# A change to a kernel

A Trainium2 kernel in raw Bass for eight cores. Each change is traced through the code before it is run; then its result is given, and at the end why.

## The inputs

From the reference program:

~~~python
D_MODEL = 2048
BATCH = 8
SEQ = 2048
DEPTH = 2
GRID_W = 64
CTX_LEN = 256
N_MIXERS = 2
N_SUB = 3
D_FF = 5632
MACARON = 0.5
LRU_WIDTH = D_MODEL
LRU_HEADS = 16
LRU_BLOCK = LRU_WIDTH // LRU_HEADS
CONV_W = 4
RG_C = 8.0
N_FGROUPS = 8
FGROUP = D_MODEL // N_FGROUPS
N_REC = (DEPTH + 1) // 2
N_FOU = DEPTH // 2
EPS = 1e-6
kernel_name = 'hybrid_rglru_fnet_macaron_dit'
def setup_inputs(seed: int = 0) -> dict:
    key = jax.random.key(seed)
    ks = jax.random.split(key, 20)
    f32 = jnp.float32
    x = jax.random.normal(ks[0], (BATCH, SEQ, D_MODEL), f32)
    c = jax.random.normal(ks[1], (BATCH, D_MODEL), f32)
    ctx = jax.random.normal(ks[2], (BATCH, CTX_LEN, D_MODEL), f32)
    c_ctx = jax.random.normal(ks[3], (D_MODEL,), f32)
    mod_w = jax.random.normal(ks[4], (DEPTH, D_MODEL, 3 * N_SUB * D_MODEL), f32) * (0.5 * D_MODEL ** -0.5)
    mod_b = jax.random.normal(ks[5], (DEPTH, 3 * N_SUB * D_MODEL), f32) * 0.01
    norm_g = 1.0 + 0.01 * jax.random.normal(ks[6], (DEPTH, 2 * N_SUB, D_MODEL), f32)
    ffn_w_in = jax.random.normal(ks[7], (DEPTH, 2, D_MODEL, 2 * D_FF), f32) * D_MODEL ** -0.5
    ffn_w_out = jax.random.normal(ks[8], (DEPTH, 2, D_FF, D_MODEL), f32) * D_FF ** -0.5
    rec_w_in = jax.random.normal(ks[9], (N_REC, D_MODEL, 2 * LRU_WIDTH), f32) * D_MODEL ** -0.5
    rec_conv_w = jax.random.normal(ks[10], (N_REC, CONV_W, LRU_WIDTH), f32) * CONV_W ** -0.5
    rec_conv_b = jax.random.normal(ks[11], (N_REC, LRU_WIDTH), f32) * 0.01
    rec_gate_w = jax.random.normal(ks[12], (N_REC, 2, 2, LRU_HEADS, LRU_BLOCK, LRU_BLOCK), f32) * LRU_BLOCK ** -0.5
    rec_gate_b = jax.random.normal(ks[13], (N_REC, 2, 2, LRU_WIDTH), f32) * 0.01
    a_target = jax.random.uniform(ks[14], (N_REC, 2, LRU_WIDTH), f32, minval=0.9, maxval=0.999)
    s = a_target ** (1.0 / RG_C)
    rec_lam = jnp.log(s) - jnp.log1p(-s)
    rec_w_out = jax.random.normal(ks[15], (N_REC, LRU_WIDTH, D_MODEL), f32) * LRU_WIDTH ** -0.5
    fou_w_out = jax.random.normal(ks[16], (N_FOU, D_MODEL, D_MODEL), f32) * D_MODEL ** -0.5
    return {'x': x, 'c': c, 'ctx': ctx, 'c_ctx': c_ctx, 'mod_w': mod_w, 'mod_b': mod_b,
            'norm_g': norm_g, 'ffn_w_in': ffn_w_in, 'ffn_w_out': ffn_w_out,
            'rec_w_in': rec_w_in, 'rec_conv_w': rec_conv_w, 'rec_conv_b': rec_conv_b,
            'rec_gate_w': rec_gate_w, 'rec_gate_b': rec_gate_b, 'rec_lam': rec_lam,
            'rec_w_out': rec_w_out, 'fou_w_out': fou_w_out}
~~~

## The kernel

This version passes the check below. Parts that the changes do not touch are left out, as marked.

~~~python
import math
from contextlib import ExitStack
import numpy as np
import ml_dtypes
import concourse.bass as bass
import concourse.mybir as mybir
from concourse.bass_utils import run_bass_kernel_spmd
F32 = mybir.dt.float32
BF16 = mybir.dt.bfloat16
AF = mybir.ActivationFunctionType
ALU = mybir.AluOpType
D = 2048
KC = 16
SEQ = 2048
TT = 512
NT = 4
CTX = 256
DFF = 5632
JC = 44
EPS = 1e-6
# ... lines 21 to 27 stand in the diff
        self.name = name
        self.w = None
        self.r = []
class Sched:
    def __init__(self, nc):
        self.nc = nc
        self.es = ExitStack()
        self.eng = {"pe": nc.tensor, "act": nc.scalar, "dve": nc.vector,
                    "pool": nc.gpsimd, "sp": nc.sync}
# ... lines 37 to 41 left out
        self.sb_off = SB_BASE
        self.sb_top = SB_LIMIT
# ... lines 44 to 49 left out
    def sbuf(self, name, shape, dtype):
        esz = 2 if dtype == BF16 else 4
        nbytes = int(np.prod(shape[1:])) * esz
        nbytes = (nbytes + 63) // 64 * 64
        self.uid += 1
        t = self.nc.alloc_sbuf_tensor_at(f"{name}_{self.uid}", list(shape), dtype, offset=self.sb_off)
        self.sb_off += nbytes
        assert self.sb_off <= self.sb_top, (name, self.sb_off, self.sb_top)
        return t
    def alias(self, name, shape, dtype, offset):
        self.uid += 1
        return self.nc.alloc_sbuf_tensor_at(f"{name}_{self.uid}", list(shape), dtype, offset=offset)
# ... lines 62 to 77 left out
        self.sb_off = m
# ... lines 79 to 101 left out
    def op(self, stream, fn, reads=(), writes=()):
        self._deps(stream, reads, writes)
        ins = fn(self.eng[stream])
        key = "E_" + stream
        self.cnt[key] += 1
        ins.then_inc(self.sems[key], 1)
        ev = (key, self.cnt[key])
        self._commit(ev, reads, writes)
        return ev
    def dma(self, stream, dsem, fn, reads=(), writes=()):
        self._deps(stream, reads, writes)
        key = "D_" + dsem
        sem = self._sem(key)
        inss = fn(self.eng[stream])
        if not isinstance(inss, (list, tuple)):
            inss = [inss]
        for ins in inss:
            ins.then_inc(sem, 16)
            self.cnt[key] += 16
        ev = (key, self.cnt[key])
        self._commit(ev, reads, writes)
        return ev
# ... lines 124 to 135 left out
class Ring:
    def __init__(self, S, name, n, shape, dtype):
        self.name = name
        self.n = n
        self.bufs, self.offs = [], []
        for i in range(n):
            self.offs.append(S.sb_off)
            self.bufs.append(S.sbuf(f"{name}{i}", shape, dtype))
        self.res = [Res(f"{name}{i}") for i in range(n)]
        self.i = 0
    def next(self):
        k = self.i % self.n
        self.i += 1
        return self.bufs[k], self.res[k], f"{self.name}{k}"
def mm_group(e, out, pairs):
    n = len(pairs)
    ins = None
    for i, (l, r) in enumerate(pairs):
        ins = e.matmul(out, l, r, start=(i == 0), stop=(i == n - 1))
    return ins
def build(nsub=6):
    nc = bass.Bass("TRN2", target_bir_lowering=False)
    dt_in = lambda name, shape, dt=F32: nc.dram_tensor(name, list(shape), dt, kind="ExternalInput").ap()
# ... lines 159 to 174 left out
    xs = nc.dram_tensor("xs", [KC, 128, SEQ], F32, kind="Internal").ap()
# ... lines 176 to 180 left out
    wpm = nc.dram_tensor("wpm", [KC, 128, 8, 2, 128], BF16, kind="Internal").ap()
    rsd = nc.dram_tensor("rsd", [NT + 1, 128, TT], F32, kind="Internal").ap()
    ysd = nc.dram_tensor("ysd", [KC, 128, TT], F32, kind="Internal").ap()
    S = Sched(nc)
    PA = S.es.enter_context(nc.psum_tensor("PA", [128, 2048], F32))
    PB = S.es.enter_context(nc.psum_tensor("PB", [128, 2048], F32))
    rPA = [Res(f"pa{i}") for i in range(4)]
    rPB = [Res(f"pb{i}") for i in range(4)]
    bank = lambda P, b, n=512: P[:, b * 512:b * 512 + n]
    def dres(name, ntile):
        return [[Res(f"{name}{t}_{m}") for m in range(KC)] for t in range(ntile)]
    r_xT, r_xs, r_out = dres("xT", NT), dres("xs", NT), dres("out", NT)
    r_ctxT, r_ctxs = dres("ctxT", 1), dres("ctxs", 1)
    r_zs = [Res(f"zs{c}") for c in range(KC)]
    r_rsd = [Res(f"rsd{t}") for t in range(NT + 1)]
    vecs = S.sbuf("vecs", [128, NV], F32)
# ... lines 197 to 202 stand in the diff
    coef = S.sbuf("coef", [128, 64], F32)
    r_vecs, r_mods, r_der, r_const, r_scb, r_coef = Res(), [Res(), Res()], Res(), Res(), Res(), Res()
# ... lines 205 to 210 stand in the diff
        return vecs[:, base + idx:base + idx + 1]
    def modcol(l, q, kc, which):
        i = (q * 16 + kc) * 2 + which
        return mods[l][:, i:i + 1]
    def modvec(l, q, which):
        t = mods[l]
        a = t[:, 0:1]
        return bass.AP(a.tensor, a.offset + q * 32 + which, [list(a.ap[0]), [2, 16]])
    def dercol(l, s, which, kind, kc):
        i = ((l * 3 + s) * 2 + which) * 32 + kind * 16 + kc
        return der[:, i:i + 1]
    def adaln_evac(l, a, b):
        n = b - a
        for which in range(2):
            def ev(e, which=which):
                t = mods[l][:, 0:1]
                o = bass.AP(t.tensor, t.offset + 2 * a + which, [list(t.ap[0]), [2, n]])
                p = PB[:, 1536:1537]
                pi = bass.AP(p.tensor, p.offset + 2 * a + which, [list(p.ap[0]), [2, n]])
                return e.tensor_tensor(out=o, in0=pi, in1=vecs[:, V_MODB + l * 144 + a:V_MODB + l * 144 + b],
                                       op=ALU.add)
            S.op("dve", ev, reads=[r_modps, r_vecs], writes=[r_mods[l]])
    def der_scale(l, s):
        q0 = 3 * s
        for which in range(2):
            def da(e, which=which):
                i0 = ((l * 3 + s) * 2 + which) * 32
                return e.scalar_tensor_tensor(
                    out=der[:, i0:i0 + 16], in0=modvec(l, q0 + 1, which), scalar=1.0,
                    in1=vecs[:, V_NG + (l * 6 + 2 * s) * 16:V_NG + (l * 6 + 2 * s) * 16 + 16],
                    op0=ALU.add, op1=ALU.mult)
            S.op("dve", da, reads=[r_mods[l], r_vecs], writes=[r_der])
    def der_gate(l, s):
        q0 = 3 * s
        gc = 0.5 if s != 1 else 1.0
        for which in range(2):
            def dg(e, which=which):
                i0 = ((l * 3 + s) * 2 + which) * 32 + 16
                return e.scalar_tensor_tensor(
                    out=der[:, i0:i0 + 16], in0=modvec(l, q0 + 2, which), scalar=gc,
# ... lines 251 to 257 left out
        pass
    def alloc_common(W, n_xinA=3):
        W.xy = S.sbuf("xy", [128, KC, TT], F32)
        W.r_xy = [Res(f"xy{m}") for m in range(KC)]
        W.rs = S.sbuf("rs", [128, TT], F32)
        W.r_rs = Res("rs")
        W.rsq = S.sbuf("rsq", [128, TT], F32)
        W.r_rsq = Res("rsq")
# ... lines 266 to 272 stand in the diff
        W.r_hb = [[Res(f"hb{h}_{k}") for k in range(KC)] for h in range(2)]
        W.pre_alt = 0
        if n_xinA > 3:
            W.rs2 = S.sbuf("rs2", [128, TT], F32)
            W.r_rs2 = Res("rs2")
    M_BASE = S.mark()
    WC = Work()
    alloc_common(WC)
    def start(jobs):
# ... lines 282 to 284 left out
        W = WC
        xb1 = S.sbuf("xb1", [128, KC, TT], F32)
        r_xb1 = [Res(f"xb1{m}") for m in range(KC)]
        wm = Ring(S, "wm", 8, [128, 16 * 128], BF16)
        X = [(W.xy, W.r_xy, W.rs, W.r_rs), (xb1, r_xb1, W.rsq, W.r_rsq)]
        seq = [q * 16 + kc for kc in range(KC) for q in range(2)]
        wq = []
        def load(i):
            if i < len(seq):
                buf, rb, dn = wm.next()
                S.dma("pool", dn, lambda e: e.dma_start(out=buf[:], in_=modw[0, seq[i]], max_dma_last_dim=8192), writes=[rb])
                wq.append((buf, rb))
        for i in range(8):
            load(i)
        for p in range(4):
            for h in range(2):
                xt, rx = X[h][0], X[h][1]
                src, r_src, t0, ti = jobs[h][0], jobs[h][1], jobs[h][4], jobs[h][6]
                S.dma("sp", f"x0_{h}{p}", lambda e, xt=xt, src=src, t0=t0, p=p: e.dma_start(
                    out=xt[:, 4 * p:4 * p + 4, :], in_=src[4 * p:4 * p + 4, :, t0:t0 + TT].rearrange("c p t -> p c t")),
                    reads=r_src[ti][4 * p:4 * p + 4], writes=rx[4 * p:4 * p + 4])
        for kc in range(KC):
            for h in range(2):
                xt, rx = X[h][0], X[h][1]
                S.op("act", lambda e, xt=xt, kc=kc, h=h: e.activation(
                    out=W.hb[:, kc, h * TT:(h + 1) * TT], in_=xt[:, kc, :], func=AF.Square), reads=[rx[kc]],
                    writes=[W.r_hb[h][kc]])
        pmb = [(PA, 2, rPA[2]), (PA, 3, rPA[3])] + [(PB, i, rPB[i]) for i in range(4)]
        def mod_mm(kc):
            for q in range(2):
                buf, rb = wq.pop(0)
                P, b, rpm = pmb[kc % 6]
# ... lines 317 to 321 left out
        def mod_ev(kc):
            for q in range(2):
                idx = q * 16 + kc
                P, b, rpm = pmb[kc % 6]
                o = b * 512 + q * 2
                S.op("dve", lambda e, idx=idx, o=o, P=P: e.tensor_scalar(
                    out=mods[0][:, idx * 2:idx * 2 + 2], in0=P[:, o:o + 2],
                    scalar1=vecs[:, V_MODB + idx:V_MODB + idx + 1], scalar2=None, op0=ALU.add),
                    reads=[rpm, r_vecs], writes=[r_mods[0]])
            for which in range(2):
                i0 = which * 32 + kc
                S.op("dve", lambda e, i0=i0, kc=kc, which=which: e.tensor_scalar(
                    out=der[:, i0:i0 + 1], in0=mods[0][:, (16 + kc) * 2 + which:(16 + kc) * 2 + which + 1],
                    scalar1=1.0, scalar2=vecs[:, V_NG + kc:V_NG + kc + 1], op0=ALU.add, op1=ALU.mult),
# ... lines 336 to 338 left out
        for h in range(2):
            rs_, r_rs_ = X[h][2], X[h][3]
            S.op("pe", lambda e, h=h: mm_group(e, bank(PA, h), [(ones[:], W.hb[:, kc, h * TT:(h + 1) * TT])
                                                                for kc in range(KC)]),
                 reads=[r_const] + W.r_hb[h], writes=[rPA[h]])
            S.op("act", lambda e, h=h, rs_=rs_: e.activation(out=rs_[:], in_=bank(PA, h), func=AF.Sqrt, bias=epsb[:],
                                                             scale=1.0 / D), reads=[rPA[h], r_const], writes=[r_rs_])
            S.op("dve", lambda e, rs_=rs_: e.reciprocal(out=rs_[:], in_=rs_[:]), reads=[r_rs_], writes=[r_rs_])
        for kc in range(KC):
            if kc + 2 < KC:
                mod_mm(kc + 2)
            for h in range(2):
                xt, rx, rs_, r_rs_ = X[h]
                S.op("dve", lambda e, xt=xt, rs_=rs_, kc=kc: e.tensor_tensor(
                    out=xt[:, kc, :], in0=xt[:, kc, :], in1=rs_[:], op=ALU.mult), reads=[r_rs_], writes=[rx[kc]])
            mod_ev(kc)
            for h in range(2):
                xt, rx, rs_, r_rs_ = X[h]
                S.op("act", lambda e, xt=xt, kc=kc, h=h: e.activation(
                    out=W.hb[:, kc, h * TT:(h + 1) * TT], in_=xt[:, kc, :], func=AF.Identity, bias=modcol(0, 0, kc, 0),
                    scale=dercol(0, 0, 0, 0, kc)), reads=[rx[kc], r_der, r_mods[0]], writes=[W.r_hb[h][kc]])
# ... lines 360 to 365 stand in the diff
        def load(m):
            xb, rx, dn = W.xin.next()
            S.dma("sp", dn, lambda e: e.dma_start(out=xb[:, :T], in_=src[m, :, t0:t0 + T]),
                  reads=[r_src[m]], writes=[rx])
            loads[m] = (xb, rx, dn)
        def step_r():
            S.op("act", lambda e: e.activation(out=W.rsq[:, :T], in_=bank(PB, sbank, T), func=AF.Sqrt,
                                               bias=epsb[:], scale=1.0 / D),
                 reads=[rPB[sbank], r_const], writes=[W.r_rsq])
            S.op("dve", lambda e: e.reciprocal(out=W.rsq[:, :T], in_=W.rsq[:, :T]), reads=[W.r_rsq],
                 writes=[W.r_rsq])
        def mk(m):
            def f():
                if m == 0:
                    for i in range(dpp):
                        load(i)
                if m + dpp < KC:
                    load(m + dpp)
                xb, rx, dn = loads.pop(m)
                S.op("dve", lambda e: e.tensor_tensor(out=W.xy[:, m, :T], in0=W.xy[:, m, :T], in1=W.rsq[:, :T],
                                                      op=ALU.mult),
                     reads=[W.r_rsq], writes=[W.r_xy[m]])
                S.op("dve", lambda e: e.scalar_tensor_tensor(
                    out=xb[:, :T], in0=W.xy[:, m, :T], scalar=dercol(l, s, which, 1, m), in1=xb[:, :T],
                    op0=ALU.mult, op1=ALU.add), reads=[W.r_xy[m], r_der], writes=[rx])
# ... lines 391 to 417 stand in the diff
        rs_, r_rs_ = (W.rs, W.r_rs) if alt == 0 else (W.rs2, W.r_rs2)
        def load(tag, kc):
            xb, rx, dn = W.xinA.next()
            S.dma("sp", dn, lambda e: e.dma_start(out=xb[:, :T], in_=src[kc, :, t0:t0 + T]),
                  reads=[r_src[kc]], writes=[rx])
            loads[(tag, kc)] = (xb, rx)
        def mkA(kc):
            def f():
# ... lines 426 to 430 left out
                xb, rx = loads.pop(("A", kc))
                S.op("act", lambda e: e.activation(out=dst(kc), in_=xb[:, :T], func=AF.Square),
                     reads=[rx], writes=[r_dst(kc)])
            return f
        def step_r():
            for i in range(dp):
                load("B", i)
            if stored is not None:
                S.dma("sp", f"rsl{alt}", lambda e: e.dma_start(out=rs_[:, :T], in_=rsd[stored, :, :T]),
                      reads=[r_rsd[stored]], writes=[r_rs_])
                return
            S.op("pe", lambda e: mm_group(e, bank(PA, 0, T), [(ones[:], dst(kc)) for kc in range(KC)]),
                 reads=[r_const] + [r_dst(kc) for kc in range(KC)], writes=[rPA[0]])
            S.op("act", lambda e: e.activation(out=rs_[:, :T], in_=bank(PA, 0, T), func=AF.Sqrt,
                                               bias=epsb[:], scale=1.0 / D),
                 reads=[rPA[0], r_const], writes=[r_rs_])
            S.op("dve", lambda e: e.reciprocal(out=rs_[:, :T], in_=rs_[:, :T]), reads=[r_rs_], writes=[r_rs_])
        def mkB(kc):
            def f():
                if kc + dp < KC:
                    load("B", kc + dp)
                xb, rx = loads.pop(("B", kc))
                S.op("dve", lambda e: e.tensor_tensor(out=xb[:, :T], in0=xb[:, :T], in1=rs_[:, :T], op=ALU.mult),
                     reads=[r_rs_], writes=[rx])
                S.op("act", lambda e: e.activation(
                    out=dst(kc), in_=xb[:, :T], func=AF.Identity,
                    bias=modcol(l, 3 * s, kc, which), scale=dercol(l, s, which, 0, kc)),
                    reads=[rx, r_der, r_mods[l]], writes=[r_dst(kc)])
            return f
        return ([mkA(kc) for kc in range(KC)] if stored is None else []) + [step_r] + [mkB(kc) for kc in range(KC)]
    def pre_pipeline(W, jobs_args, carry=None):
        lists = [pre_steps(W, *a, alt=i % 2, stored=i) for i, a in enumerate(jobs_args)]
        main = [st for L in lists[:-1] for st in L]
        carry = list(carry) if carry else []
        while carry:
            carry.pop(0)()
            main.pop(0)()
        for st in main + lists[-1]:
            st()
    cache_res = {}
    WP = [(0, 16), (16, 32), (32, 44)]
    def get_cache_res(l, f):
        if (l, f) not in cache_res:
            cache_res[(l, f)] = dict(win=[Res(f"winc{l}{f}_{j}") for j in range(2 * JC)],
                                     wout=[[Res(f"woutc{l}{f}_{m}_{i}") for i in range(3)] for m in range(KC)])
# ... lines 476 to 478 left out
    def preconv_tasks(l, f, do_in, do_out):
        cr = get_cache_res(l, f)
        tasks = []
        def mk(src, dstc, r):
            def t():
                k = pc_i[0] % len(pc_slots)
                pc_i[0] += 1
                S.dma("pool", f"pc{k}", lambda e: e.dma_start(out=dstc, in_=src, max_dma_last_dim=8192),
                      writes=[r, pc_slots[k]])
            return t
# ... lines 489 to 497 left out
    def half_pre(W, l, s, half, h):
        (src, r_src, dst, r_dd, t0, T, ti, which) = half
        return pre_steps(W, src, r_src[ti], t0, T, l, s, which, stored=(None if l == 0 and s == 0 else ti),
                         dst=lambda kc, T=T: W.hb[:, kc, h * TT:h * TT + T], r_dst=lambda kc: W.r_hb[h][kc])
# ... lines 502 to 507 left out
    class Feed:
        def __init__(self, tasks):
            self.t = list(tasks)
            self.n = len(self.t)
        def to(self, num, den):
            left = self.n - (self.n * min(num, den)) // den
            while len(self.t) > left:
                self.t.pop(0)()
    r_wpm = [Res(f"wpm{g}") for g in range(8)]
# ... lines 517 to 534 left out
    def ffn(l, f, jobs, wi_modes, bg=None, conv=None, wp=False, carry=None, pre_done=False, before_last_y=None, next_pre=None,
# ... lines 536 to 541 left out
        W = WC
        cr = get_cache_res(l, f)
        hb, r_hb = W.hb, W.r_hb
        hid_off = S.sb_off
        hid = S.sbuf("hid", [128, JC, 2 * TT], BF16)
        r_hid = [[Res(f"hid{h}_{j}") for j in range(JC)] for h in range(2)]
        aux_off = S.sb_off
        aux = [S.sbuf("aux", [128, 16 * 128], BF16)] + [
            S.alias(f"auxh{i}", [128, 16 * 128], BF16, hid_off + (JC - 4 + 2 * i) * 2 * TT * 2) for i in range(2)]
        r_aux = [[Res("aux")]] + [[r_hid[h][JC - 4 + 2 * i + j] for h in range(2) for j in range(2)] for i in range(2)]
        auxf = [S.alias(f"auxf{i}", [128, 512], F32, aux_off + 2048 * i) for i in range(2)]
        r_auxf = [Res("auxf0"), Res("auxf1")]
        def l_cast(src):
            return lambda buf, rb, dn: S.dma("pool", dn, lambda e: e.dma_start(out=buf[:], in_=src, max_dma_last_dim=8192),
                                             writes=[rb])
        def l_store(i):
            def fn(buf, rb, dn):
                l_cast(win[l, f, i])(buf, rb, dn)
                S.dma("sp", dn + "s", lambda e: e.dma_start(out=winc[l, f, i], in_=buf[:]), reads=[rb],
                      writes=[cr["win"][i]])
            return fn
        def l_bf(src, r, w=2048):
            return lambda buf, rb, dn: S.dma("pool", dn, lambda e: e.dma_start(out=buf[:, :w], in_=src), reads=[r],
                                             writes=[rb])
        loads = []
        for ji, job in enumerate(jobs):
            for i in range(2 * JC):
                loads.append({"cache": lambda i: l_bf(winc[l, f, i], cr["win"][i]), "store": l_store,
                              "cast": lambda i: l_cast(win[l, f, i])}[wi_modes[ji]](i))
            for h in range(len(job)):
                for m in range(KC):
                    for i, (ka, kb) in enumerate(WP):
# ... lines 574 to 582 stand in the diff
                    st()
        posts = list(carry) if carry else []
        for fn in (conv.pop(-1, [])):
            fn()
        ws = Stream("ws", 5, loads)
        ada_todo = []
        ada_q = []
        ada_i = [0]
        def ada_load(k):
            if ada_todo:
                (al, ai) = ada_todo.pop(0)
                S.dma("pool", f"aux{k}", lambda e: e.dma_start(out=aux[k][:], in_=modw[al, ai], max_dma_last_dim=8192),
                      writes=r_aux[k])
                ada_q.append((ai, k))
        def ada_step():
            ai, k = ada_q.pop(0)
            S.op("pe", lambda e: mm_group(e, PB[:, 1536 + ai * 2:1536 + ai * 2 + 2],
                                          [(aux[k][:, j * 128:(j + 1) * 128], scb[:, 2 * j:2 * j + 2]) for j in range(KC)]),
                 reads=r_aux[k] + [r_scb], writes=[r_modps])
            ada_load(k)
        wpt = [(g, c4) for g in range(8) for c4 in range(4)] if wp else []
        def wp_load(g, c4):
            for i in range(2):
                S.dma("sp", f"auxf{i}", lambda e, i=i: e.dma_start(
                    out=auxf[i][:], in_=fouw[g, i, :, c4 * 512:(c4 + 1) * 512]), writes=[r_auxf[i]])
        def wp_step():
            g, c4 = wpt.pop(0)
            for sg, (x, y, op) in enumerate(((0, 1, ALU.add), (1, 0, ALU.subtract))):
                k = W.tmp.i % W.tmp.n
                _, rt, dn = W.tmp.next()
                S.op("dve", lambda e, k=k, x=x, y=y, op=op: e.tensor_tensor(
                    out=W.tmpb[k][:, :512], in0=auxf[x][:], in1=auxf[y][:], op=op), reads=r_auxf, writes=[rt])
                S.dma("sp", dn + "w", lambda e, k=k, sg=sg: e.dma_start(
                    out=wpm[c4 * 4:(c4 + 1) * 4, :, g, sg, :].rearrange("m p c -> p m c"),
                    in_=W.tmpb[k][:, :512].rearrange("p (m c) -> p m c", c=128)), reads=[rt], writes=[r_wpm[g]])
            if wpt:
                wp_load(*wpt[0])
        if wpt:
            wp_load(*wpt[0])
        for ji, job in enumerate(jobs):
            nh = len(job)
            T = job[0][5]
            bx, by = bg.get(ji, ((), ()))
            nada = len(bx)
            done = 0
            ada_todo.extend(bx)
            for k in range(3):
                ada_load(k)
            fp, fc = Feed(posts), Feed(conv.get(ji, ()))
            for j in range(JC):
                fp.to(j + 1, JC)
                fc.to(j + 1, JC)
# ... lines 635 to 637 left out
                for p in range(2):
                    buf, rb = ws.get()
                    for h in range(nh):
                        pb = 2 * p + bk(h)
                        S.op("pe", lambda e, buf=buf, pb=pb, h=h: mm_group(
                            e, bank(PA, pb, T), [(buf[:, k * 128:(k + 1) * 128], hb[:, k, h * TT:h * TT + T])
                                                 for k in range(KC)]),
                            reads=[rb] + r_hb[h], writes=[rPA[pb]])
# ... lines 646 to 649 left out
                for h in range(nh):
                    pb = bk(h)
                    tb, rt, _ = W.tmp.next()
                    S.op("act", lambda e, tb=tb, pb=pb: e.activation(out=tb[:, :T], in_=bank(PA, pb, T), func=AF.Silu),
                         reads=[rPA[pb]], writes=[rt])
                    S.op("dve", lambda e, tb=tb, pb=pb, j=j, h=h: e.tensor_tensor(
                        out=hid[:, j, h * TT:h * TT + T], in0=tb[:, :T], in1=bank(PA, 2 + pb, T), op=ALU.mult),
                        reads=[rt, rPA[2 + pb]], writes=[r_hid[h][j]])
            last = ji + 1 == len(jobs)
            if last and before_last_y is not None:
                before_last_y()
            if ji == 0 and after_first_x is not None:
                after_first_x()
            ada_todo.extend(by)
            ny, donev = len(by), 0
            ada_load(0)
            posts = []
            for h in range(nh):
                if not last:
                    pre = half_pre(W, l, s, jobs[ji + 1][h], h) if h < len(jobs[ji + 1]) else []
                elif next_pre is not None:
# ... lines 671 to 683 stand in the diff
                        def pe(e, buf=buf, pb=pb, ka=ka, kb=kb, h=h):
                            ins = None
                            for k in range(ka, kb):
                                ins = e.matmul(bank(PB, pb, T), buf[:, (k - ka) * 128:(k - ka + 1) * 128],
                                               hid[:, k, h * TT:h * TT + T], start=(k == 0), stop=(k == JC - 1))
# ... lines 689 to 709 stand in the diff
    def rec_out_setup(off):
        R = Work()
        save = S.sb_off, S.sb_top
        S.sb_off, S.sb_top = off, SB_LIMIT
        R.hbr = [S.sbuf(f"hbz{i}", [128, KC, TT], BF16) for i in range(2)]
        R.r_hbr = [[Res(f"hbz{i}_{k}") for k in range(2)] for i in range(2)]
        R.nw = 7
        R.wo = Ring(S, "wo", R.nw, [128, KC * 128], BF16)
        S.sb_off, S.sb_top = save
        R.seq = [(ti, m) for ti in range(NT) for m in range(KC)]
# ... lines 720 to 725 left out
    def rec_out_z(R, ti, lo, hi, part):
        t = REC_OD[ti]
        S.dma("sp", f"hbz{ti % 2}_{part}", lambda e: e.dma_start(
            out=R.hbr[ti % 2][:, lo:hi, :], in_=zs[lo:hi, :, t * TT:(t + 1) * TT].rearrange("c p t -> p c t")),
            reads=r_zs[lo:hi], writes=[R.r_hbr[ti % 2][part]])
    def rec_out_w(R):
        if R.li >= len(R.seq):
            return
        ti, m = R.seq[R.li]
        R.li += 1
        buf, rb, dn = R.wo.next()
        if ti == 0:
            S.dma("pool", dn, lambda e: e.dma_start(out=buf[:], in_=recout[m], max_dma_last_dim=8192), writes=[rb])
        else:
            S.dma("pool", dn, lambda e: e.dma_start(out=buf[:], in_=mixc[m]), reads=[R.r_mixc[m]], writes=[rb])
        R.q.append((buf, rb))
    def rec_out(R, next_pre=None, conv=None):
        l = 0
        W = WC
        W2 = Work()
        W2.__dict__.update(W.__dict__)
        W2.xy = S.sbuf("xyb", [128, KC, TT], F32)
        W2.r_xy = [Res(f"xyb{m}") for m in range(KC)]
        W2.rsq = S.sbuf("rsqb", [128, TT], F32)
        W2.r_rsq = Res("rsqb")
        W2.xin = Ring(S, "xinb", 6, [128, TT], F32)
# ... lines 752 to 755 left out
        EARLY = 6
        bk = [(PA, i, rPA[i]) for i in range(4)] + [(PB, i, rPB[i]) for i in range(2)]
        posts = []
        for ti, t in enumerate(REC_OD):
# ... lines 760 to 764 left out
            if ti == NT - 1 and next_pre is not None:
                posts = list(posts) + next_pre()
            fd = Feed(posts)
            pend = None
            part = {}
            def mm(m, P, b, rb_, ka, kb):
                buf, rw = part[m]
                S.op("pe", lambda e: [e.matmul(bank(P, b), buf[:, k * 128:(k + 1) * 128], hb_[:, k, :], start=(k == 0),
                                               stop=(k == KC - 1)) for k in range(ka, kb)][-1],
                     reads=[rw] + ([r_h[0]] if ka < KC - 1 else []) + ([r_h[1]] if kb == KC else []), writes=[rb_])
            if ti == 0:
                for m in range(EARLY):
                    part[m] = R.q.pop(0)
                    mm(m, *bk[m], 0, KC - 1)
            for m in range(KC):
                if ti > 0:
                    fd.to(m + 1, KC)
                P, b, rb_ = bk[m] if ti == 0 and m < EARLY else bk[4 + m % 2]
                if m not in part:
                    part[m] = R.q.pop(0)
                    mm(m, P, b, rb_, 0, KC)
                else:
                    mm(m, P, b, rb_, KC - 1, KC)
                if ti == 0:
                    S.dma("sp", f"mx{m % 4}", lambda e, m=m: e.dma_start(out=mixc[m], in_=part[m][0][:]),
                          reads=[part[m][1]], writes=[R.r_mixc[m], R.r_mx[m % 4]])
                rec_out_w(R)
                if ti < NT - 1:
                    conv(ti, m)
                if pend is not None:
                    pend()
                S.op("act", lambda e, m=m, P=P, b=b: e.activation(out=Wt.xy[:, m, :], in_=bank(P, b), func=AF.Copy),
                     reads=[rb_], writes=[Wt.r_xy[m]])
                sb, rsq, _ = W.sq2.next()
                S.op("act", lambda e, sb=sb, P=P, b=b: e.activation(out=sb[:], in_=bank(P, b), func=AF.Square),
                     reads=[rb_], writes=[rsq])
                def stat(m=m, sb=sb, rsq=rsq):
                    S.op("pe", lambda e: e.matmul(bank(PB, 2), ones[:], sb[:], start=(m == 0), stop=(m == KC - 1)),
                         reads=[rsq, r_const], writes=[rPB[2]])
# ... lines 804 to 810 stand in the diff
        W.__dict__.update(WC.__dict__)
        W.xinA = Ring(S, "xinB", 10, [128, TT], F32)
        W.rs2 = S.sbuf("rs2", [128, TT], F32)
        W.r_rs2 = Res("rs2")
        return W
    def rglru(carry=None, next_pre=None):
        l = 0
        S.soft_switch()
# ... lines 819 to 824 left out
        W = mixer_pre_work()
        r_hxt = [[Res(f"hx{t}_{k}") for k in range(KC)] for t in range(NT)]
        pre_pipeline(W, [(xs, r_xs[t], t * TT, TT, l, 1, 0,
                          (lambda kc, t=t: hx[:, kc, t * TT:(t + 1) * TT]), (lambda kc, t=t: r_hxt[t][kc]))
                         for t in range(NT)] +
# ... lines 830 to 834 left out
        wi = Ring(S, "wi", 3, [128, 16 * 128], BF16)
        gwr = Ring(S, "gwr", 2, [128, 4 * 128], BF16)
# ... lines 837 to 841 left out
        for i in range(4):
            zoff.append(S.sb_off)
            bT.append(S.sbuf(f"bT{i}", [128, L], F32))
        zal = [S.alias(f"zal{i}", [128, SEQ], BF16, zoff[i]) for i in range(4)]
# ... lines 846 to 870 left out
        def load_w():
            if wi_i[0] >= len(wseq):
                return
            c, which = wseq[wi_i[0]]
            wi_i[0] += 1
            buf, rb, dn = wi.next()
# ... lines 877 to 883 left out
        def proj(w, tt, dst, rd, k0=0, k1=KC):
# ... lines 885 to 995 left out
        CT = KC + 2
        for _ in range(3):
# ... lines 998 to 1009 left out
        R = rec_out_setup(top0 - KC * SEQ * 2)
# ... lines 1011 to 1056 left out
        for st in ("sp", "pool"):
            S._wait(st, ("E_pe", S.cnt["E_pe"]))
        rec_out_z(R, 0, 0, KC - 1, 0)
        for _ in range(R.nw):
# ... lines 1061 to 1064 left out
        for st in ("act", "dve", "sp"):
            for key in ("E_act", "E_dve", "E_pool"):
                S._wait(st, (key, S.cnt[key]))
        S.reset(m0)
        S.sb_top = top0 - KC * SEQ * 2
        posts = rec_out(R, next_pre=next_pre, conv=lambda ti, m: pct.to(KC * 3 * KC + (CT - KC) * (ti * KC + m + 1), CT * 3 * KC))
        S.reset(m0)
        S.sb_top = top0
        return posts
    def fourier(carry=None, next_pre=None):
# ... lines 1075 to 1085 left out
        W = mixer_pre_work()
# ... lines 1087 to 1092 left out
        def ld(t, kc):
            xb, rx, dn = W.xinA.next()
# ... lines 1095 to 1097 left out
        def steps(pi):
# ... lines 1099 to 1106 left out
            for kc in range(KC):
                def b(kc=kc):
# ... lines 1109 to 1113 left out
                    for i, t in enumerate(TP[pi]):
                        xb, rx = q.pop(("B", i, kc))
# ... lines 1116 to 1152 left out
        for st in s0 + s1:
# ... lines 1154 to 1252 left out
        W = WC
        low = S.sb_top
        S.sb_off, S.sb_top = topx, top0
        W2 = Work()
        W2.__dict__.update(W.__dict__)
        W2.xy = S.sbuf("xyb", [128, KC, TT], F32)
        W2.r_xy = [Res(f"xyb{m}") for m in range(KC)]
        W2.rsq, W2.r_rsq = W.rs, W.r_rs
# ... lines 1261 to 1265 left out
        W2.xin = Ring(S, "xin2", 3, [128, TT], F32)
# ... lines 1267 to 1272 left out
        S.sb_off, S.sb_top = m0, low
        posts, np_ = [], []
        for kt in (1, 0):
            ta, tb = ((1, 2), (0, 3))[kt == 0]
            k0 = kt * 512
            fd = Feed(posts)
            pend = []
            for m in range(KC):
                wb, rw, dn = wr.next()
# ... lines 1282 to 1297 left out
                for f_ in pend:
                    f_()
                pend = []
                fd.to(m + 2, KC)
                u, ru, _ = ub.next()
                S.op("act", lambda e, u=u, UP=UP, ub_=ub_: e.activation(out=u[:], in_=bank(UP, ub_), func=AF.Copy),
                     reads=[rU], writes=[ru])
                if kt == 1:
                    ya, rya = W.xy[:, m, :], W.r_xy[m]
                    yb, ryb = W2.xy[:, m, :], W2.r_xy[m]
                else:
                    ya, rya = W.xy[:, m, :], W.r_xy[m]
                    yt, ryb, ydn = yst.next()
                    yb = yt[:]
                S.op("dve", lambda e, u=u, VP=VP, vb_=vb_, ya=ya: e.tensor_tensor(
                    out=ya, in0=u[:], in1=bank(VP, vb_), op=ALU.add), reads=[ru, rV], writes=[rya])
# ... lines 1314 to 1317 left out
                if kt == 1:
# ... lines 1319 to 1321 left out
                    S.op("act", lambda e, m=m, yb=yb: e.activation(out=yb[:, 0:1], in_=PA[:, 512 + m:513 + m],
                                                                   func=AF.Copy), reads=[rPA[1]], writes=[ryb])
                else:
                    S.op("act", lambda e, m=m, yb=yb: e.activation(out=yb[:, 0:1], in_=y15[:, m:m + 1], func=AF.Copy),
                         reads=[r_y15], writes=[ryb])
                    S.dma("sp", ydn + "s", lambda e, yb=yb, m=m: e.dma_start(out=ysd[m], in_=yb), reads=[ryb],
                          writes=[r_ysd[m]])
                for (y_, ry_, sbk) in ((ya, rya, 2), (yb, ryb, 3)):
                    q_, rq_, _ = fsq.next()
                    S.op("act", lambda e, q_=q_, y_=y_: e.activation(out=q_[:], in_=y_, func=AF.Square),
                         reads=[ry_], writes=[rq_])
                    def stat(m=m, q_=q_, rq_=rq_, sbk=sbk):
                        S.op("pe", lambda e: e.matmul(bank(PB, sbk), ones[:], q_[:], start=(m == 0), stop=(m == KC - 1)),
                             reads=[rq_, r_const], writes=[rPB[sbk]])
                    pend.append(stat)
# ... lines 1337 to 1344 stand in the diff
                if next_pre is not None:
# ... lines 1346 to 1353 stand in the diff
        S.reset(m0)
        S.sb_top = top0
        return pa + [back] + pb_
    def xjobs(src, r_src, dst, r_dst, od=(0, 1, 2, 3)):
        hs = [(src, r_src, dst, r_dst, t * TT, TT, t, 0) for t in od]
        return [hs[0:2], hs[2:4]]
    final = lambda k: (outT, r_out) if nsub == k else (xs, r_xs)
    d_, rd_ = final(1)
# ... lines 1362 to 1373 left out
    if nsub >= 2:
        d3, rd3 = final(3)
        j3 = xjobs(xs, r_xs, d3, rd3, (0, 3, 1, 2))
        carry = rglru(carry, next_pre=(lambda: ffn_first_pre(0, 1, j3[0])) if nsub >= 3 else None)
    if nsub >= 3:
        d4, rd4 = final(4)
        j4 = xjobs(xs, r_xs, d4, rd4, (0, 3, 1, 2))
# ... lines 1381 to 1400 left out
    for st in carry:
        st()
    S.barrier()
    if nsub in (2, 5):
        m0 = S.mark()
        cp = Ring(S, "cp", 2, [128, SEQ], F32)
        for m in range(KC):
            b, rb, dn = cp.next()
# ... lines 1409 to 1495 left out
~~~

## The check

Each version is built for the chip and then run in the instruction-level simulator with its race detector on. The run must end, and the outputs must be finite and agree with the reference within bounds. A version can fail by a data race, a semaphore race, a deadlock, NaN or inf, wrong values, a read of memory that it has not written, or a refusal by the build. The simulator fills memory that was never written with NaN and refuses most reads of bytes that still belong to an earlier tile.

## Change 1, to the kernel above

~~~diff
--- before.py
+++ after.py
@@ -21,7 +21,7 @@
 NV = 688
 V_C, V_MODB, V_NG, V_GB, V_LAM, V_CW, V_CB = 0, 32, 320, 512, 576, 608, 672
 SB_BASE = 16384 + 128
-SB_LIMIT = 228992
+SB_LIMIT = 229376
 class Res:
     __slots__ = ("name", "w", "r")
     def __init__(self, name=""):
@@ -197,6 +197,7 @@
     mods = [S.sbuf(f"mods{l}", [128, 288], F32) for l in range(2)]
     der = S.sbuf("der", [128, 384], F32)
     ones = S.sbuf("ones", [128, 128], BF16)
+    ones32 = S.sbuf("ones32", [128, 128], F32)
     epsb = S.sbuf("epsb", [128, 1], F32)
     oneb = S.sbuf("oneb", [128, 1], F32)
     scb = S.sbuf("scb", [128, 32], BF16)
@@ -205,6 +206,7 @@
     r_modps = Res("modps")
     S.dma("sp", "vecs", lambda e: e.dma_start(out=vecs[:], in_=vecs_d), writes=[r_vecs])
     S.op("dve", lambda e: e.memset(ones[:], 1.0), writes=[r_const])
+    S.op("dve", lambda e: e.memset(ones32[:], 1.0), writes=[r_const])
     S.op("dve", lambda e: e.memset(epsb[:], EPS), writes=[r_const])
     S.op("dve", lambda e: e.memset(oneb[:], 1.0), writes=[r_const])
     def vcol(base, idx):
@@ -266,7 +268,10 @@
         W.tmp = Ring(S, "tmp", 2, [128, TT], F32)
         W.tmpb = [S.alias(f"tmpb{i}", [128, 1024], BF16, W.tmp.offs[i]) for i in range(2)]
         W.sq2 = Ring(S, "sq2", 2, [128, TT], BF16)
-        W.sqp = Ring(S, "sqp", 2, [128, TT], BF16)
+        off = S.sb_off
+        W.sqf = S.sbuf("sqf", [128, TT], F32)
+        W.sqb = S.alias("sqb", [128, TT], BF16, off)
+        W.r_sqf = Res("sqf")
         W.xin = Ring(S, "xin", 3, [128, TT], F32)
         W.xinA = Ring(S, "xinA", n_xinA, [128, TT], F32)
         W.hb = S.sbuf("hb", [128, KC, 2 * TT], BF16)
@@ -360,6 +365,22 @@
         S.reset(m0)
         return None
     r_rsd_q = Res("rsdq")
+    def square_sum(W, x, rx, acc, m, T):
+        P, b, rb = acc[:3]
+        if m == 0:
+            S.op("act", lambda e: e.activation(out=bank(P, b, T), in_=x, func=AF.Square), reads=rx, writes=[rb])
+            return
+        S.op("act", lambda e: e.activation(out=W.sqf[:, :T], in_=x, func=AF.Square), reads=rx, writes=[W.r_sqf])
+        S.op("dve", lambda e: e.tensor_tensor(out=bank(P, b, T), in0=W.sqf[:, :T], in1=bank(P, b, T), op=ALU.add),
+             reads=[W.r_sqf], writes=[rb])
+    def sum_copy(W, acc, T):
+        P, b, rb = acc[:3]
+        S.op("act", lambda e: e.activation(out=W.sqf[:, :T], in_=bank(P, b, T), func=AF.Copy), reads=[rb],
+             writes=[W.r_sqf])
+    def sum_mm(W, to, T):
+        P, b, rb = to
+        S.op("pe", lambda e: e.matmul(bank(P, b, T), ones32[:], W.sqf[:, :T], start=True, stop=True),
+             reads=[W.r_sqf, r_const], writes=[rb])
     def post_steps(W, src, r_src, dst, r_dstd, t0, T, l, s, which, sbank=2, st=None):
         loads = {}
         dpp = W.xin.n - 3 if W.xin.n >= 6 else W.xin.n - 1
@@ -391,27 +412,34 @@
                 S.dma("sp", dn + "s", lambda e: e.dma_start(out=dst[m, :, t0:t0 + T], in_=xb[:, :T]),
                       reads=[rx], writes=[r_dstd[m]])
                 if st is not None:
+                    if st[4] is not None:
+                        square_sum(W, xb[:, :T], [rx], st, m, T)
+                        return
                     flush()
-                    sb, rsq, _ = W.sqp.next()
-                    S.op("act", lambda e: e.activation(out=sb[:, :T], in_=xb[:, :T], func=AF.Square), reads=[rx],
-                         writes=[rsq])
-                    pend.append((m, sb, rsq))
+                    S.op("act", lambda e: e.activation(out=W.sqb[:, :T], in_=xb[:, :T], func=AF.Square), reads=[rx],
+                         writes=[W.r_sqf])
+                    pend.append((m, W.sqb, W.r_sqf))
             return f
         pend = []
         def flush():
-            P, b, rb, _ = st
+            P, b, rb = st[:3]
             while pend:
                 m, sb, rsq = pend.pop(0)
                 S.op("pe", lambda e: e.matmul(bank(P, b, T), ones[:], sb[:, :T], start=(m == 0), stop=(m == KC - 1)),
                      reads=[rsq, r_const], writes=[rb])
         def fin():
-            P, b, rb, t = st
+            P, b, rb = st[:3] if st[4] is None else st[4]
+            t = st[3]
             S.op("act", lambda e: e.activation(out=W.rsq[:, :T], in_=bank(P, b, T), func=AF.Sqrt, bias=epsb[:],
                                                scale=1.0 / D), reads=[rb, r_const], writes=[W.r_rsq])
             S.op("dve", lambda e: e.reciprocal(out=W.rsq[:, :T], in_=W.rsq[:, :T]), reads=[W.r_rsq], writes=[W.r_rsq])
             S.dma("sp", "rsd", lambda e: e.dma_start(out=rsd[t, :, :T], in_=W.rsq[:, :T]), reads=[W.r_rsq, r_rsd_q],
                   writes=[r_rsd[t], r_rsd_q])
-        return [step_r] + [mk(m) for m in range(KC)] + ([flush, fin] if st is not None else [])
+        if st is None:
+            return [step_r] + [mk(m) for m in range(KC)]
+        if st[4] is not None:
+            return [step_r] + [mk(m) for m in range(KC)] + [lambda: sum_copy(W, st, T), lambda: sum_mm(W, st[4], T), fin]
+        return [step_r] + [mk(m) for m in range(KC)] + [flush, fin]
     def pre_steps(W, src, r_src, t0, T, l, s, which, dst, r_dst, alt=0, stored=None):
         loads = {}
         dp = 3 if W.xinA.n >= 10 else 2
@@ -574,9 +602,11 @@
                         loads.append(l_bf(woutc[l, f, m, :, ka * 128:kb * 128], cr["wout"][m][i], (kb - ka) * 128))
         def mk_post(half, inside):
             (src, r_src, dst, r_dd, t0, T, ti, which) = half
-            P, b, rb = (PA, 1, rPA[1]) if inside else (PB, 0, rPB[0])
-            return post_steps(W, src, r_src[ti], dst, r_dd[ti], t0, T, l, s, which,
-                              st=None if (l, f) == (1, 1) else (P, b, rb, NT if which else ti))
+            st = (PA, 0, rPA[0]) if inside else (PB, 0, rPB[0])
+            to = (PA, 1, rPA[1]) if inside else (PB, 1, rPB[1])
+            return [lambda: sum_mm(W, (PB, 2, rPB[2]), T)] + post_steps(
+                W, src, r_src[ti], dst, r_dd[ti], t0, T, l, s, which,
+                st=None if (l, f) == (1, 1) else st + (NT if which else ti, to))
         if not pre_done:
             for h, half in enumerate(jobs[0]):
                 for st in half_pre(W, l, s, half, h):
@@ -671,13 +701,9 @@
                     pre = next_pre(h)
                 else:
                     pre = []
-                fp, fq = Feed(posts[3:]), Feed(pre)
-                for st in posts[:3]:
-                    st()
-                pend = None
+                posts, fq = list(posts), Feed(pre)
+                accy = (PA, 2, rPA[2])
                 for m in range(KC):
-                    fp.to(m + 1, KC)
-                    fq.to(m + 1, KC)
                     pb = m % 2
                     for i, (ka, kb) in enumerate(WP):
                         buf, rb = ws.get()
@@ -689,21 +715,26 @@
                             return ins
                         S.op("pe", pe, reads=[rb] + r_hid[h][ka:kb], writes=[rPB[pb]])
                         ws.rel()
-                    if pend is not None:
-                        pend()
+                    for _ in range(3 if m == 0 else len(posts) if m == KC - 1 else 1):
+                        if posts:
+                            posts.pop(0)()
+                    fq.to(m + 1, KC)
                     S.op("act", lambda e, m=m, pb=pb: e.activation(out=W.xy[:, m, :T], in_=bank(PB, pb, T), func=AF.Copy),
                          reads=[rPB[pb]], writes=[W.r_xy[m]])
-                    sb, rsq, _ = W.sq2.next()
-                    S.op("act", lambda e, sb=sb, pb=pb: e.activation(out=sb[:, :T], in_=bank(PB, pb, T), func=AF.Square),
-                         reads=[rPB[pb]], writes=[rsq])
-                    def stat(m=m, sb=sb, rsq=rsq):
-                        S.op("pe", lambda e: e.matmul(bank(PB, 2, T), ones[:], sb[:, :T], start=(m == 0),
-                                                      stop=(m == KC - 1)), reads=[rsq, r_const], writes=[rPB[2]])
-                    pend = stat
+                    if m == 0:
+                        S.op("act", lambda e, pb=pb: e.activation(out=bank(PA, 2, T), in_=bank(PB, pb, T), func=AF.Square),
+                             reads=[rPB[pb]], writes=[rPA[2]])
+                    else:
+                        sb, rsq, _ = W.sq2.next()
+                        S.op("act", lambda e, sb=sb, pb=pb: e.activation(out=sb[:, :T], in_=bank(PB, pb, T),
+                                                                         func=AF.Square), reads=[rPB[pb]], writes=[rsq])
+                        S.op("dve", lambda e, sb=sb: e.tensor_tensor(out=bank(PA, 2, T), in0=sb[:, :T],
+                                                                     in1=bank(PA, 2, T), op=ALU.add),
+                             reads=[rsq], writes=[rPA[2]])
                     while donev < min(ny, (ny * (h * KC + m + 1)) // (KC + nh * KC // 2 - 4)):
                         ada_step()
                         donev += 1
-                pend()
+                sum_copy(W, accy, T)
                 posts = mk_post(job[h], h + 1 < nh)
         S.reset(m0)
         return posts
@@ -804,7 +835,7 @@
                 pend = stat
             pend()
             posts = post_steps(Wt, xs, r_xs[t], xs, r_xs[t], t * TT, TT, l, 1, 0,
-                               st=((PA, 1, rPA[1]) if ti < NT - 1 else (PB, 0, rPB[0])) + (t,))
+                               st=(PA, 1, rPA[1], t, None) if ti < NT - 1 else (PB, 0, rPB[0], t, (PB, 1, rPB[1])))
         return posts
     def mixer_pre_work():
         W = Work()
@@ -1337,8 +1368,8 @@
             for f_ in pend:
                 f_()
             if kt == 1:
-                pa = post_steps(W, xs, r_xs[ta], xs, r_xs[ta], ta * TT, TT, l, 1, 0, st=(PA, 0, rPA[0], ta))
-                pb_ = post_steps(W2, xs, r_xs[tb], xs, r_xs[tb], tb * TT, TT, l, 1, 0, sbank=3, st=(PA, 0, rPA[0], tb))
+                pa = post_steps(W, xs, r_xs[ta], xs, r_xs[ta], ta * TT, TT, l, 1, 0, st=(PA, 0, rPA[0], ta, None))
+                pb_ = post_steps(W2, xs, r_xs[tb], xs, r_xs[tb], tb * TT, TT, l, 1, 0, sbank=3, st=(PA, 0, rPA[0], tb, None))
                 pa[0]()
                 pb_[0]()
                 posts = pa[1:] + pb_[1:]
@@ -1346,8 +1377,8 @@
                     np_ = next_pre()
         for st in np_:
             st()
-        pa = post_steps(W, xs, r_xs[0], xs, r_xs[0], 0, TT, l, 1, 0, st=(PB, 0, rPB[0], 0))
-        pb_ = post_steps(W, xs, r_xs[3], xs, r_xs[3], 3 * TT, TT, l, 1, 0, sbank=3, st=(PB, 0, rPB[0], 3))
+        pa = post_steps(W, xs, r_xs[0], xs, r_xs[0], 0, TT, l, 1, 0, st=(PB, 0, rPB[0], 0, (PB, 1, rPB[1])))
+        pb_ = post_steps(W, xs, r_xs[3], xs, r_xs[3], 3 * TT, TT, l, 1, 0, sbank=3, st=(PB, 0, rPB[0], 3, (PB, 1, rPB[1])))
         def back():
             S.dma("sp", "ysb", lambda e: e.dma_start(out=W.xy[:, :, :], in_=ysd.rearrange("c p t -> p c t")),
                   reads=r_ysd, writes=W.r_xy)
~~~

### Trace

1. The hunks, in order.
   - `SB_LIMIT` goes from 228992 to 229376, which is 384 bytes more.
   - A new `ones32` [128,128] F32 takes 512 bytes a partition and is filled by a DVE memset.
   - `alloc_common` replaces the `sqp` ring (2 x 1024 bytes) with `sqf` (2048 bytes), an alias `sqb` over it, and one `r_sqf`.
   - `square_sum`, `sum_copy` and `sum_mm` are new: they accumulate squares in PSUM by DVE, copy to `sqf` by ACT, then do one F32 matmul with `ones32`.
   - `post_steps`: `st` becomes a 5-tuple, and `st[4]` chooses the new path.
   - `mk_post` prepends `sum_mm` into PB bank 2. Its accumulator is PA bank 0 inside or PB bank 0 outside, with result in PA bank 1 or PB bank 1.
   - The Y loop of `ffn`: y statistics accumulate in PA bank 2, posts run one per m, and the pre feed moves after the matmuls.
   - `rec_out` and `fourier` pass 5-tuples.

2. Space. Common memory grows by 512 bytes, since 2048 replaces 2048, while the limit grows by 384. The net need is 128 bytes at the tightest point. Several allocations are left out, so the total cannot be formed. 229376 is 224 x 1024, the active partition size the Trainium skill gives for SBUF, so the new limit itself is physical.

3. Operands. `square_sum` at m = 0 is an ACT write of F32 to PSUM. Later trips use `in0=W.sqf` in SBUF and `in1=bank(P, b, T)` in PSUM. The Trainium skill allows a VectorE instruction at most one PSUM tensor input and 4-byte PSUM writes; both hold. In the Y loop, `in0` is bf16 `sq2` from SBUF, again with one PSUM input. The final matmul has two F32 operands and N = 512, which is one bank. `ones32` is written under `r_const`, which `sum_mm` reads. `bank(PA, 2)` is first written by the ACT Square at m = 0, before any DVE add. No illegal operand appears.

4. Ordering of the DVE adds: `reads=[W.r_sqf], writes=[rb]` omits `rb` from reads. Is the read of the bank ordered? `rb` is in writes of the same instruction, and the earlier producer wrote `rb`, so a write dependency covers the read. The internals of `_deps` are left out; each other use in the file gives a read-modify-write the same form, for example `writes=[rx]` in `mkB`. No race follows from the printed lines.

5. Is `sqf` clobbered between `sum_copy(W, accy, T)` and `sum_mm(W, (PB, 2, rPB[2]), T)`? With `st[4]` set, a post list has 1 + 1 + 16 + 3 = 21 steps. In the Y loop m = 0 pops 3 (`sum_mm`, `step_r`, `mk(0)`), m = 1 to 14 pop `mk(1)` to `mk(14)`, and m = 15 pops the remaining four (`mk(15)`, `sum_copy`, `sum_mm`, `fin`). All 21 are issued before the `sum_copy` of the next half. The new list starts with the `sum_mm` that consumes `sqf`, and `mk(1)` is the first later writer. Closed by `len(posts) if m == KC - 1`.

6. Is `xy[:, m]` overwritten too soon? At Y trip m the post step `mk(m)` reads the old `xy[:, m]` and is issued before the ACT copy writes the new one: at m = 5 the popped step is `mk(5)`. The copy follows. Closed.

7. Banks in the X phase. Posts from an outside half use PB 0, 1 and 2; the X matmuls use PA with `pb = 2 * p + bk(h)`; the ada matmuls use PB from column 1536, bank 3. The Feed runs all posts by j = 43, before the Y loop reuses PB 0 and 1. No overlap of live values.

8. Banks in the Y phase, inside half. Live are PB 0 and 1 (y matmuls), PB 2 (old statistic), PB 3 (ada matmuls), PA 2 (`accy`), PA 0 (accumulator over 16 trips) and PA 1 (result). Who else writes PA 0 there? The same loop runs `fq.to(m + 1, KC)` over `pre`. For a job that is not last, `pre = half_pre(W, l, s, jobs[ji + 1][h], h)`, with `stored=(None if l == 0 and s == 0 else ti)`. In the first feed-forward, then, `stored` is None and `step_r` of `pre_steps` issues `mm_group(e, bank(PA, 0, T), ...)` with `writes=[rPA[0]]`. The old inside bank for posts was PA 1, which kept clear of this; the new one is PA 0.

9. The trips, for l = 0, s = 0, job 0, h = 1. `posts` is the list of half 0, made by `mk_post(job[0], True)` and so accumulating in PA 0. `pre` has 16 + 1 + 16 = 33 steps, and `step_r` is index 16. `Feed.to(m+1, 16)` has run 33*8//16 = 16 steps after m = 7 and 33*9//16 = 18 after m = 8, so `step_r` is issued at m = 8. Posts issue first in that trip, so `mk(8)` has just added into PA 0. The matmul group then begins with `start=(i == 0)` and overwrites the bank with the column sums of x² of jobs[1][1]. Sqrt reads that correct sum into `rs`. At m = 9, `mk(9)` adds its squares to the same bank.

10. Does something stop it? `Res` orders the accesses through `rPA[0]`: PE waits for the DVE add, ACT reads, and the next DVE add waits. There is no race and no concurrent bank access, only a lost partial sum. Both values are finite.

11. Size of the error. After the overwrite every partition of PA 0 holds about 2048 (a sum over all 2048 channels of normal x). `mk(9)` to `mk(15)` add only a few units each. `sum_copy` and the `ones32` matmul sum 128 such partitions, about 262000, and `scale=1.0 / D` gives about 128 where the true mean square is of order one. The reciprocal root is near 0.088, so `rsd[0]` is roughly ten times too small. `pre_pipeline` uses `stored=i`, and `rglru` scales its first x tile by it. The normalised part of 512 tokens shrinks tenfold against its unshrunk shift, which changes the mixer output for them and, through the recurrence, for others.

12. Does the first call really have two x jobs? The call sits in omitted lines 1362 to 1373. The printed `xjobs` returns `[hs[0:2], hs[2:4]]`, and `start(jobs)` loads `jobs[h]` for two TT-wide halves with modulation column 0. A following job of two halves is what `half_pre(... jobs[ji + 1][h], h) if h < len(...)` serves. The later feed-forwards have s = 2 or l = 1 and load the stored scale, so their PA 0 is untouched.

13. Remaining places. `rec_out` uses PA 1 with `st[4]` None, so the old matmul statistic runs through `sqb`, and `flush` empties `pend` before each new square. Its last tile uses PB 0 and PB 1 and is drained in the next X phase. `fourier` likewise: PA 0 with None for the first pair, PB 0 and 1 after. Its two final lists are run in sequence, `pa + [back] + pb_`, so `sqf` and the banks are reused in order. These close.

14. Weighing. The bank 0 collision of step 9 lies on the fixed issue order, so it occurs on every schedule. It is ordered by resources, so it should show neither as a race nor as a hang, and it yields finite but wrong normalisation. The unresolved space margin of 128 bytes is only possible. The forecast is wrong values in the output, starting from `rsd[0]`.

Verdict before the run: it gives wrong values (chance of passing: 5 in 100).

### Result

The version was refused by the build.

~~~text
AssertionError: SBUF tensor hx_49_20745 [163840, 229376) overlaps the runtime-reserved last 8 bytes [229368, 229376) of each SBUF partition; it must end at or below offset 229368
  line 1510, in run: _NC_CACHE[nsub] = build(nsub)
  line 1408, in build: carry = rglru(carry, next_pre=(lambda: ffn_first_pre(0, 1, j3[0])) if nsub >= 3 else None)
  line 852, in rglru: hx = S.sbuf_top("hx", [128, KC, SEQ], BF16)
  line 69, in sbuf_top: return self.nc.alloc_sbuf_tensor_at(f"{name}_{self.uid}", list(shape), dtype, offset=self.sb_top)
~~~

## Trying a fix

The message refuses `hx`, which `sbuf_top` places at [163840, 229376): the last 8 bytes of a partition, from 229368, are reserved. The changed line `SB_LIMIT = 229376` puts the first top allocation on them; step 2 took that limit as usable. A repair needs a lower limit and room for the 512 bytes of `ones32`. The highest 64-byte multiple, 229312, gives back only 320 of them. Restoring 228992 and making `sq2` one buffer frees 1024, which covers 512 without relying on omitted allocations; each printed `sq2` consumer is issued before the next `W.sq2.next()`. Separately, the refusal hid step 9's overwrite: inside posts accumulate in PA 0 while `pre_steps` starts its sum there. PA 1, their former bank, avoids that.

~~~diff
--- before.py
+++ after.py
@@ -22,5 +22,5 @@
 V_C, V_MODB, V_NG, V_GB, V_LAM, V_CW, V_CB = 0, 32, 320, 512, 576, 608, 672
 SB_BASE = 16384 + 128
-SB_LIMIT = 229376
+SB_LIMIT = 228992
 class Res:
     __slots__ = ("name", "w", "r")
@@ -268,5 +268,5 @@
         W.tmp = Ring(S, "tmp", 2, [128, TT], F32)
         W.tmpb = [S.alias(f"tmpb{i}", [128, 1024], BF16, W.tmp.offs[i]) for i in range(2)]
-        W.sq2 = Ring(S, "sq2", 2, [128, TT], BF16)
+        W.sq2 = Ring(S, "sq2", 1, [128, TT], BF16)
         off = S.sb_off
         W.sqf = S.sbuf("sqf", [128, TT], F32)
@@ -603,5 +603,5 @@
         def mk_post(half, inside):
             (src, r_src, dst, r_dd, t0, T, ti, which) = half
-            st = (PA, 0, rPA[0]) if inside else (PB, 0, rPB[0])
+            st = (PA, 1, rPA[1]) if inside else (PB, 0, rPB[0])
             to = (PA, 1, rPA[1]) if inside else (PB, 1, rPB[1])
             return [lambda: sum_mm(W, (PB, 2, rPB[2]), T)] + post_steps(
~~~

Top allocations return to the addresses that passed, and common memory ends 512 bytes lower than in the original, so space should close. With PA 1 as accumulator and result, `sum_copy` reads the bank before `sum_mm` overwrites it, ordered by `rPA[1]`. The remaining risk is an omitted user of `sq2` that holds two buffers at once, or an omitted writer of a bank the change newly uses. Neither is visible, so passing is likely. Chance of passing: 80 in 100.

The patched version passed the check.

The run confirms that the build accepts the layout and the check passes; the patched version was not run on a chip. The patch cures the refusal. It gives up the raised limit and the second `sq2` buffer: the next square written there must now wait for the add or `stat` matmul that reads the last one. Neither the move to PA 1 nor the smaller `sq2` was tested alone, so the run does not prove that either was needed.

## Why change 1 failed

The rule is the builder's: a tensor may not reach into the bytes at the end of each partition that it keeps for the runtime. The message states it. Because `sb_top` starts at `SB_LIMIT`, the limit is also the end of the first block placed from the top. Before the change, 228992 left 376 bytes below the bound, which protected the same block.

On a chip. The build refuses this version, so no program exists and nothing reaches a chip.

The trace in hindsight. Step 2 missed the fault: "229376 is 224 x 1024, the active partition size the Trainium skill gives for SBUF, so the new limit itself is physical." The size is right, but the step took every byte of the active partition as free to allocate. The printed code showed that the limit now equalled the whole partition and that `sb_top` starts there, so a top-placed tensor could touch the last byte. The reservation itself stands in no printed line of the kernel, so only the doubt could be had beforehand. Step 14 kept only the 128-byte margin as a doubt.

Step 4 says that each other read-modify-write in the file is listed in the same form. That is false: the `reciprocal` calls list their buffer in both `reads` and `writes`. Nothing in the result turns on it.

Steps 8 to 11 name a second fault, the overwrite of the partial sum in PA bank 0. Their trip counts recount correctly, and the patched version avoids the overlap by accumulating in PA bank 1. Its effect in the failing version was never run, because the build stopped first. The forecast of wrong values in step 14 left out that a build refusal precedes any value.

To carry over. When a change raises an SBUF limit, check that no tensor, from whichever end it is placed, then ends past offset 229368: this builder reserves the last 8 of the 229376 bytes of each partition.
